# A change to a kernel

A Trainium2 kernel in Tile for eight cores. Each change is traced through the code before it is run; then its result is given, and at the end why.

## The inputs

From the reference program:

~~~python
D_MODEL = 1024
BATCH = 1
SEQ = 1024
DEPTH = 2
GRID_W = 64
CTX_LEN = 256
HEAD_DIM = 64
D_CONV = 512
CONV_K = 31
NA_HEADS = 8
NA_MAX_ROWS = 8
NA_COLS = 16
WA_HEADS = 8
WA_KV_HEADS = 2
WA_WINDOW = 128
WA_BLOCK = 128
ROPE_BASE = 10000.0
EPS = 1e-6
D_NA = NA_HEADS * HEAD_DIM
D_WA = WA_HEADS * HEAD_DIM
D_WA_KV = WA_KV_HEADS * HEAD_DIM
SPLIT_SIZES = (2 * D_CONV, D_CONV, D_NA, D_NA, D_NA, D_NA, D_WA, D_WA_KV, D_WA_KV, D_WA, 3 * D_MODEL)
D_IN = sum(SPLIT_SIZES)
SPLIT_POINTS = tuple(int(v) for v in np.cumsum(SPLIT_SIZES)[:-1])
SPLIT_STARTS = (0,) + SPLIT_POINTS
kernel_name = 'hybrid_conv_natten_swa_prefix_dit_block'
_drawn_inputs = setup_float32
def setup_float32(seed: int = 0) -> dict:
    key = jax.random.key(0)
    ks = jax.random.split(key, 24)
    L = DEPTH
    def nrm(k, shape, s):
        return jax.random.normal(k, shape, jnp.float32) * s
    return {
        'x': nrm(ks[0], (BATCH, SEQ, D_MODEL), 1.0),
        'c': nrm(ks[1], (BATCH, D_MODEL), 1.0),
        'ctx': nrm(ks[2], (BATCH, CTX_LEN, D_MODEL), 1.0),
        'c_ctx': nrm(ks[3], (D_MODEL,), 1.0),
        'norm_g': 1.0 + nrm(ks[4], (L, D_MODEL), 0.02),
        'w_ada': nrm(ks[5], (L, D_MODEL, 3 * D_MODEL), 0.5 * D_MODEL ** -0.5),
        'b_ada': nrm(ks[6], (L, 3 * D_MODEL), 0.02),
        'w_in': nrm(ks[7], (L, D_MODEL, D_IN), D_MODEL ** -0.5),
        'conv_w': nrm(ks[8], (L, CONV_K, D_CONV), CONV_K ** -0.5),
        'conv_b': nrm(ks[9], (L, D_CONV), 0.02),
        'cln_g': 1.0 + nrm(ks[10], (L, D_CONV), 0.02),
        'cln_b': nrm(ks[11], (L, D_CONV), 0.02),
        'w_proj_a': nrm(ks[12], (L, D_CONV, D_MODEL), D_CONV ** -0.5),
        'na_q_norm': 1.0 + nrm(ks[13], (L, HEAD_DIM), 0.02),
        'na_k_norm': 1.0 + nrm(ks[14], (L, HEAD_DIM), 0.02),
        'na_rpb': nrm(ks[15], (L, NA_HEADS, 2 * NA_MAX_ROWS - 1, 2 * NA_COLS - 1), 0.1),
        'w_proj_b': nrm(ks[16], (L, D_NA, D_MODEL), D_NA ** -0.5),
        'wa_q_norm': 1.0 + nrm(ks[17], (L, HEAD_DIM), 0.02),
        'wa_k_norm': 1.0 + nrm(ks[18], (L, HEAD_DIM), 0.02),
        'wa_sink': nrm(ks[19], (L, WA_HEADS), 1.0),
        'w_proj_c': nrm(ks[20], (L, D_WA, D_MODEL), D_WA ** -0.5),
        'w_o': nrm(ks[21], (L, D_MODEL, D_MODEL), D_MODEL ** -0.5),
    }
def setup_float32(seed=0):
    import zlib
    import numpy as np
    out = dict(_drawn_inputs(seed))
    spreads = {}
    factors = {'ctx': 4.247,
     'norm_g': 8.0,
     'b_ada': 5.991,
     'conv_b': 8.0,
     'cln_g': 8.0,
     'cln_b': 8.0,
     'na_q_norm': 8.0,
     'na_k_norm': 8.0,
     'na_rpb': 8.0,
     'wa_q_norm': 8.0,
     'wa_k_norm': 8.0,
     'wa_sink': 8.0}
    for name, (base, spread) in spreads.items():
        noise = np.random.default_rng([zlib.crc32(name.encode()), seed]).standard_normal(out[name].shape)
        drawn = base * np.exp(spread * noise) if base else spread * noise
        out[name] = jnp.asarray(drawn.astype(out[name].dtype))
    for name, factor in factors.items():
        out[name] = (out[name] * factor).astype(out[name].dtype)
    return out
def setup_inputs():
    return {k: jnp.asarray(v).astype(jnp.bfloat16) for k, v in setup_float32(0).items()}
~~~

## The kernel

This version passes the check below. Parts that the changes do not touch are left out, as marked.

~~~python
import contextlib
import numpy as np
import ml_dtypes
import concourse.bass as bass
from concourse import mybir
BF = mybir.dt.bfloat16
F16 = mybir.dt.float16
F32 = mybir.dt.float32
AF = mybir.ActivationFunctionType
OP = mybir.AluOpType
AX = mybir.AxisListType
ALL8 = ("core_a", "core_b", "hbm")
NEG = -1e30
EPS = 1e-6
ST = dict(glu=0, agate=1024, nq=1536, nk=2048, nv=2560, ngate=3072, wq=3584, wkv=4096, wgate=4352, merge=4864)
def input_shard_spec():
    return {
        "x": (None, ALL8, None),
        "ctx": (None, ALL8, None),
        "w_ada": (None, None, ALL8),
        "b_ada": (None, ALL8),
    }
def _tables():
    bf = ml_dtypes.bfloat16
    P = np.arange(128)
# ... lines 26 to 65 left out
    masks = np.concatenate([nam[:, :, ::-1], wam, np.zeros((8, 128, 256))], axis=2).astype(bf)
    return consts, cs, masks
def kernel(tc, ins, outs):
# ... lines 69 to 73 left out
    fpad = [nc.dram_tensor(f"fpad{l}", (8, 832), BF) for l in range(2)]
# ... lines 75 to 78 left out
    RG = [list(range(8))]
    w_in = ins["w_in"]
    with contextlib.ExitStack() as es:
        pool = lambda name, bufs: es.enter_context(tc.sbuf_pool(name=name, bufs=bufs))
        one = pool("one", 1)
        wring = pool("wring", 4)
        xtp = pool("xtp", 2)
        sm = pool("sm", 2)
        pp = pool("pp", 2)
        dgp = pool("dgp", 3)
        mmp = es.enter_context(tc.psum_pool(name="mmp", bufs=3))
# ... lines 90 to 92 left out
        def mmps():
            return mmp.tile([128, 512], F32, name="mm", tag="mm")
        def bigps():
            return spp.tile([128, 1024], F32, name="S", tag="S")
        def ptps(dt=F16):
            return ptp.tile([128, 1024], dt, name="ptps", tag="ptps")
        def wchunk(src, tag=None, after=None):
            w = tag if tag is not None and not isinstance(tag, str) else one.tile([128, 8, 512], BF, name="wx", tag=tag) if tag else wring.tile([128, 8, 512], BF, name="w", tag="w")
            if after is not None:
                nc.vector.tensor_copy(w[0:1, 0, 0:1], after)
            kk, n = src.shape[0] // 128, src.shape[1]
            v = (w if isinstance(w, bass.AP) else w[:]).rearrange("p a b -> p (a b)")[:, 0:kk * n].rearrange("p (k n) -> p k n", n=n)
            nc.sync.dma_start(out=v, in_=src.rearrange("(k p) n -> p k n", p=128))
            return v
        def broadcast(cc, i, dst, src):
            cc.remote_dma_broadcast_einops(dst, src, remote_sem=cc.sems[i], repeat="R p f -> S p R f")
            cc.wait_inc(cc.sems[i], 16, acquire=[dst])
        def rsqrt(out, src):
            n, f = src.shape[0], src.shape[1]
            v = one.tile([128, 160], F32, name="nv")[0:n, 0:f]
            a = one.tile([128, 160], F32, name="na")[0:n, 0:f]
            b = one.tile([128, 160], F32, name="nb")[0:n, 0:f]
            I32 = mybir.dt.int32
            nc.vector.tensor_scalar(v, src, EPS, None, op0=OP.add)
            nc.vector.tensor_scalar(a.bitcast(I32), v.bitcast(I32), 1, None, op0=OP.logical_shift_right)
            nc.vector.tensor_scalar(b.bitcast(I32), a.bitcast(I32), -1.0, float(0x5F3759DF), op0=OP.mult, op1=OP.add)
            for it in range(2):
                nc.vector.tensor_tensor(a, b, b, op=OP.mult)
                nc.vector.scalar_tensor_tensor(a, v, -0.5, a, op0=OP.mult, op1=OP.mult)
                nc.vector.scalar_tensor_tensor(out if it else b, a, 1.5, b, op0=OP.add, op1=OP.mult)
        epst = one.tile([128, 1], F32, name="epst")
        nc.vector.memset(epst[:], EPS)
        def rsqrt_act(out, src):
            n, f = src.shape[0], src.shape[1]
            v = one.tile([128, 160], F32, name="nv")[0:n, 0:f]
            nc.scalar.activation(v, src, AF.Sqrt, bias=epst[0:n, :])
            nc.vector.reciprocal(out, v)
        warm = one.tile([128, 1], F32, name="warm")
        nc.vector.memset(warm[:], 0.0)
        nc.scalar.activation(warm[:], warm[:], AF.Tanh)
        cst = one.tile([128, 15 * 128], BF, name="cst")
        Rc = one.tile([16, 128], BF, name="Rc")
        R1a = one.tile([22, 128], BF, name="R1a")
        R1b = one.tile([32, 128], BF, name="R1b")
        xt_in = one.tile([128, 1024], BF, name="xt_in", tag="vn")
        cx_in = one.tile([32, 1024], BF, name="cx_in", tag="qn")
# ... lines 139 to 141 left out
        def adachunk(l):
            w = wring.tile([128, 8, 512], BF, name="w", tag="w")
            nc.sync.dma_start(out=w[:, :, 0:384], in_=ins["w_ada"][l].rearrange("(k p) n -> p k n", p=128))
            return w
# ... lines 146 to 154 left out
        everyE = one.tile([128, 10, 4, 62], F16, name="everyE")
        nc.vector.memset(everyE[:], 0.0)
        fpts = []
        for l in range(2):
            fpt = dgp.tile([128, 16, 128], BF, name="dg", tag="dg")[0:8].rearrange("p a b -> p (a b)")[:, 0:1408].rearrange("p (a b) -> p a b", b=64)
            nc.vector.memset(fpt, 0.0)
            fpts.append(fpt)
        sk1 = one.tile([1, 16], BF, name="sk1")
        sk4 = one.tile([4, 2], BF, name="sk4")
        R2 = one.tile([62, 512], BF, name="R2", tag="ax")
# ... lines 165 to 169 left out
        bias = [one.tile([128, 2, 896], BF, name=f"bias{i}") for i in range(2)]
        for i in range(2):
            nc.vector.memset(bias[i][:, :, 0:256], 0.0)
        id16 = one.tile([128, 128], F16, name="id16")
        nc.vector.tensor_copy(id16[:], ident)
        cols = one.tile([128, 70], F32, name="cols")
# ... lines 176 to 178 left out
        th = sm.tile([128, 16], F32, name="th")
        nc.scalar.activation(th[:], cols[:, 0:16], AF.Tanh, scale=0.5)
        nc.scalar.activation(warm[:], th[:, 0:1], AF.Sqrt, bias=epst[:], scale=0.0)
        cc2 = sm.tile([128, 16], F32, name="cc2")
        nc.vector.scalar_tensor_tensor(cc2[:], th[:], 1.0, cols[:, 0:16], op0=OP.add, op1=OP.mult)
        csl = one.tile([128, 8, 4], F16, name="csl")
# ... lines 185 to 189 left out
        msend = one.tile([128, 2, 6], F32, name="msend")
        mall = one.tile([128, 2, 8, 6], F32, name="mall")
        mod = one.tile([128, 2, 2, 24], F32, name="mod")
        amul = one.tile([128, 2, 2, 8], F32, name="amul")
        hgate = one.tile([128, 2, 2, 8], F32, name="hgate")
        def ada(l, wada):
            mps = mmps()
            for t in range(3):
                for k in range(8):
                    nc.tensor.matmul(mps[:, t * 4:t * 4 + 4], wada[:, k, t * 128:(t + 1) * 128], csl[:, k, :], start=(k == 0), stop=(k == 7))
            msv = msend[:, l].rearrange("p (a s) -> p a s", s=2)
            mpv = mps[:, 0:12].rearrange("p (a s) -> p a s", s=4)
            nc.vector.tensor_tensor(msv, mpv[:, :, 0:2], cols[:, 16 + 3 * l:19 + 3 * l].unsqueeze(2).to_broadcast([128, 3, 2]), op=OP.add)
            nc.vector.tensor_tensor(msv, msv, mpv[:, :, 2:4], op=OP.add)
        def mods(l):
            mv = mall[:, l].rearrange("p r (t s) -> p s r t", t=3)
            eng = nc.gpsimd
            for s in range(2):
                eng.tensor_copy(mod[:, l, s, :].rearrange("p (r t) -> p r t", t=3), mv[:, s])
                eng.tensor_scalar(hgate[:, l, s], mod[:, l, s, 16:24], 0.5, None, op0=OP.mult)
                eng.tensor_scalar(amul[:, l, s], mod[:, l, s, 8:16], 1.0, None, op0=OP.add)
                eng.tensor_tensor(amul[:, l, s], amul[:, l, s], cols[:, 22 + 8 * l:30 + 8 * l], op=OP.mult)
        everyK = one.tile([128, 8, 800], F16, name="everyK", tag="everyK")
        everyL = one.tile([128, 8, 800], F16, name="everyL", tag="everyL")
        everyV = one.tile([128, 8, 800], F16, name="everyV", tag="everyV")
# ... lines 215 to 217 left out
        for r, nm in ((24, "na_q_norm"), (26, "na_k_norm"), (28, "wa_q_norm"), (30, "wa_k_norm")):
            nc.gpsimd.dma_start(out=R1b[r:r + 2, :].rearrange("p (h d) -> p h d", h=2), in_=ins[nm][:, :].unsqueeze(1).to_broadcast([2, 2, 64]))
        for r, nm in ((0, "conv_b"), (8, "cln_g"), (16, "cln_b")):
            nc.gpsimd.dma_start(out=R1b[r:r + 8, :], in_=ins[nm][:, :].rearrange("l (k p) -> (l k) p", p=128))
        xT = xtp.tile([128, 8, 160], F32, name="xT0", tag="xT")
        sq = one.tile([128, 8, 160], BF, name="sq", tag="sq")
# ... lines 224 to 240 left out
        def norm_stat(sq, st, k):
            nc.tensor.matmul(st[:, 0:160], o1024, sq[:, k, :], start=(k == 0), stop=(k == 7))
# ... lines 243 to 245 left out
        wnk0 = wchunk(w_in[0, :, ST["nk"]:ST["nk"] + 512])
        mods(0)
        cs = one.tile([128, 256], F32, name="cs")
        nc.sync.dma_start(out=cs[:], in_=cs_d[bass.ds(pid, 1), :, :].rearrange("o p f -> (o p) f"))
        masks = one.tile([128, 1280], BF, name="masks")
        nc.sync.dma_start(out=masks[:], in_=masks_d[bass.ds(pid, 1), :, :].rearrange("o p f -> (o p) f"))
        cosb = cs[:, 0:128].unsqueeze(1)
        sinb = cs[:, 128:256].unsqueeze(1)
        cw = one.tile([128, 4, 62], BF, name="cw")
        skx = one.tile([128, 2, 18], F32, name="skx")
        def colvecs():
            ps = ptps(BF)
            nc.tensor.transpose(ps[:, 0:32], R1b[:, :], ident[0:32, 0:32])
            nc.vector.tensor_copy(cols[:, 38:70], ps[:, 0:32])
            nc.vector.tensor_scalar(cols[:, 46:62], cols[:, 46:62], 0.25, None, op0=OP.mult)
        def taps():
            ps = ptps(BF)
            for t in range(4):
                nc.tensor.transpose(ps[:, t * 62:(t + 1) * 62], R2[:, t * 128:(t + 1) * 128], ident[0:62, 0:62])
            nc.vector.tensor_scalar(cw[:].rearrange("p t a -> p (t a)"), ps[:, 0:248], 0.5, None, op0=OP.mult)
            mps = mmps()
            nc.tensor.matmul(mps[:, 0:16], ones[0:1, :], sk1[:], start=True, stop=True)
            nc.tensor.matmul(mps[:, 16:18], sel[0:4, :], sk4[:], start=True, stop=True)
            nc.vector.tensor_copy(skx[:, 0], mps[:, 0:18])
            nc.vector.tensor_scalar(skx[:, 1], mps[:, 0:18], -1.0, None, op0=OP.mult)
            for l in range(2):
                fpr = one.tile([8, 22, 64], BF, name=f"fpr{l}", tag=("qw", "gates")[l])
                nc.vector.tensor_copy(fpr[:], fpts[l][:, ::-1, ::-1])
                nc.gpsimd.dma_start(out=fpad[l][:, :].rearrange("h (a b) -> h a b", b=64), in_=fpr[:, bass.ds(nback * 2, 13), :])
        def bufof(t):
            return bias[(0, 1, 2, 0)[t]]
        def load_bias(l, t):
            bt = bufof(t)
            src = bass.AP(tensor=fpad[l], offset=48 + 1664 * t, ap=[[1, 128], [832, 2], [1, 640]])
            nc.gpsimd.dma_start(out=bt[:, :, 256:896], in_=src)
        def mask_bias(t):
            bt = bufof(t)
            nc.gpsimd.tensor_tensor(bt[:, :, 256:896], bt[:, :, 256:896], masks[:, 0:640].unsqueeze(1).to_broadcast([128, 2, 640]), op=OP.add)
        TAPS = (16, 15)
        def build_dg(l, t, c):
            d = dgp.tile([128, 16, 128], BF, name="dg", tag="dg")
            n, a = TAPS[c], 31 * l + 16 * c
            nc.gpsimd.tensor_tensor(d[:, 0:n, :], ident.unsqueeze(1).to_broadcast([128, n, 128]),
                                    cw[:, t, a:a + n].unsqueeze(2).to_broadcast([128, n, 128]), op=OP.mult)
            return d
        dgs = {}
        for l in range(2):
            full = l == 0
            NT = 160 if full else 128
            if not full:
                everyK = one.tile([128, 8, 800], F16, name="everyK1", tag="everyK")
                everyV = one.tile([128, 8, 800], F16, name="everyV1", tag="everyV")
# ... lines 298 to 301 left out
            rr = sm.tile([128, 160], F32, name="rr")
            rsqrt_act(rr[:], nst[:, 0:160])
            xn = one.tile([128, 8, 160], F32, name="xn", tag="raw")
            h = one.tile([128, 8, 160], F16, name="h")
            hd_ = xn if full else h
            if full:
                hlo = one.tile([128, 8, 160], F16, name="hlo", tag="hlo")
            for k0 in (0, 4):
                nc.vector.tensor_tensor(xn[:, k0:k0 + 4], xT[:, k0:k0 + 4], rr[:].unsqueeze(1).to_broadcast([128, 4, 160]), op=OP.mult)
                for k in range(k0, k0 + 4):
                    nc.vector.tensor_scalar(hd_[:, k, 0:128], xn[:, k, 0:128], amul[:, l, 0, k:k + 1], mod[:, l, 0, k:k + 1], op0=OP.mult, op1=OP.add)
                    nc.scalar.activation(hd_[:, k, 128:160], xn[:, k, 128:160], AF.Identity, bias=mod[:, l, 1, k:k + 1], scale=amul[:, l, 1, k:k + 1])
                    if full:
                        nc.scalar.copy(h[:, k, :], xn[:, k, :])
                        nc.vector.tensor_tensor(hlo[:, k, :], xn[:, k, :], h[:, k, :], op=OP.subtract)
            def gemm(w, cos, nt, lo=False):
                ps = mmps()
                hs = [h, hlo] if lo and full else [h]
                for i, co in enumerate(cos):
                    for hi, hx in enumerate(hs):
                        for k in range(8):
                            st, sp = k == 0 and hi == 0, k == 7 and hi == len(hs) - 1
                            for o, c, m in ([(0, co[0], 64), (64, co[1], 64)] if isinstance(co, tuple) else [(0, co, 128)]):
                                nc.tensor.matmul(ps[o:o + m, i * nt:(i + 1) * nt], w[:, k, c:c + m], hx[:, k, 0:nt], start=st, stop=sp)
                return ps[:, 0:len(cos) * nt]
            def groups(n, nt):
                g = 2 if nt == 160 else 4
                return [list(range(a, min(a + g, n))) for a in range(0, n, g)]
            def v3(ap, nt):
                return ap.rearrange("p (n t) -> p n t", t=nt)
            def norm_tiles():
                return (one.tile([128, 8, 160], F32, name="raw", tag="raw"), one.tile([128, 8, 160], F16, name="sqa", tag="sq"))
            def norm_collect(tl, ps, t0, n, nt, gcol):
                raw, sqa = tl
                nc.scalar.activation(sqa[:, t0:t0 + n, 0:nt], v3(ps, nt), AF.Square, scale=0.125)
                nc.scalar.activation(raw[:, t0:t0 + n, 0:nt], v3(ps, nt), AF.Identity, scale=gcol)
            def split(hi, lo, src):
                nc.scalar.copy(hi, src)
                nc.vector.tensor_tensor(lo, src, hi, op=OP.subtract)
            def norm_rs(tl, nt, n):
                st = mmps()
                for t in range(n):
                    nc.tensor.matmul(st[0:16, 0:nt], statm[:, t, :], tl[1][:, t, 0:nt], start=(t == 0), stop=(t == n - 1))
                rh = sm.tile([16, 160], F32, name="rh")
                rsqrt_act(rh[:, 0:nt], st[0:16, 0:nt])
                hl = sm.tile([64, 160], BF, name="hl")
                nc.vector.memset(hl[:], 0.0)
                nc.vector.tensor_copy(hl[0:16, 0:nt], rh[:, 0:nt])
                nc.vector.tensor_tensor(hl[32:48, 0:nt], rh[:, 0:nt], hl[0:16, 0:nt], op=OP.subtract)
                return hl
            def norm_scale(tl, hl, nt, g):
                rb = mmps()
                for i, t in enumerate(g):
                    nc.tensor.matmul(rb[:, i * nt:(i + 1) * nt], bcm[0:64, t, :], hl[:, 0:nt], start=True, stop=True)
                rv = tl[0][:, g[0]:g[-1] + 1, 0:nt]
                nc.vector.tensor_tensor(rv, rv, v3(rb[:, 0:len(g) * nt], nt), op=OP.mult)
            def rope(src, hi, lo, n):
# ... lines 359 to 362 left out
                t2 = sm.tile([128, 4, 128], F32, name="rt2", tag="tb")
                nc.vector.tensor_tensor(t2[:, 0:n], v3(rp[:, 0:n * 128], 128), sinb.to_broadcast([128, n, 128]), op=OP.mult)
                nc.vector.tensor_tensor(src, src, cosb.to_broadcast([128, n, 128]), op=OP.mult)
                if full:
                    nc.vector.tensor_tensor(src, src, t2[:, 0:n], op=OP.add)
                    split(hi, lo, src)
                else:
                    nc.vector.tensor_tensor(hi, src, t2[:, 0:n], op=OP.add)
            def to_parts(hi, lo, src):
                if full:
                    split(hi, lo, src)
                else:
                    nc.scalar.copy(hi, src)
            def wsl(nm, n=512, o=0, tag=None, after=None):
                return wchunk(w_in[l, :, ST[nm] + o:ST[nm] + o + n], tag, after)
            NK = 10 if full else 5
            sndK = one.tile([128, 10, 160], F16, name="sndK", tag="snd")
            sndV = one.tile([128, 5, 160], F16, name="sndV", tag="sndV")
            tk = norm_tiles()
            w = wnk0 if full else wsl("nk")
            for g in groups(4, 160):
                ps = gemm(w, [t * 128 for t in g], 160, True)
                if full and g[0] == 0:
                    colvecs()
                norm_collect(tk, ps, g[0], len(g), 160, cols[:, 64 + l:65 + l])
            wkv = wsl("wkv", 256, after=gate_ap if full else None)
            norm_collect(tk, gemm(wkv, [0], 160, True), 4, 1, 160, cols[:, 68 + l:69 + l])
            hlk = norm_rs(tk, 160, 5)
            if full:
                taps()
                for i in range(3):
                    dgs[0, i // 2, i % 2] = build_dg(0, i // 2, i % 2)
            w = wsl("nv", after=gate_ap if full else None)
            load_bias(l, 0)
            load_bias(l, 1)
            nc.scalar.copy(sndV[:, 0:2, :].rearrange("p n t -> p (n t)"), gemm(w, [0, 128], 160))
            nc.scalar.copy(sndV[:, 2:4, :].rearrange("p n t -> p (n t)"), gemm(w, [256, 384], 160))
            nc.scalar.copy(sndV[:, 4, :], gemm(wkv, [128], 160))
            broadcast(cc, 2 if full else 1, everyV[:], sndV[:].rearrange("p n t -> p (n t)"))
            if full:
                wb_, wa_ = wsl("glu", 512, 512), wsl("glu", tag="mg")
            else:
                wb_, wa_ = glu1, wsl("glu", tag="kw")
            ao = one.tile([128, 4, 160], F16, name="ao", tag="ao")
            def glu(g):
                psb = gemm(wb_, [t * 128 for t in g], NT)
                tb = sm.tile([128, 512], F32, name="tb")
                n = len(g) * NT
                nc.scalar.activation(tb[:, 0:n], psb, AF.Tanh, scale=0.5)
                psa = gemm(wa_, [t * 128 for t in g], NT)
                nc.vector.scalar_tensor_tensor(ao[:, g[0]:g[-1] + 1, 0:NT], v3(tb[:, 0:n], NT), 1.0, v3(psa, NT), op0=OP.add, op1=OP.mult)
            ggs = groups(4, NT)
            for g in ggs:
                glu(g)
            sE = one.tile([128, 4, 62], F16, name="sE")
            nc.gpsimd.tensor_copy(sE[:, :, 0:15], ao[:, :, 0:15])
            nc.gpsimd.tensor_copy(sE[:, :, 15:30], ao[:, :, 113:128])
            if full:
                nc.gpsimd.tensor_copy(sE[:, :, 30:62], ao[:, :, 128:160])
            else:
                nc.gpsimd.memset(sE[:, :, 30:62], 0.0)
            broadcast(cc, 3 if full else 2, everyE[:, 1:9].rearrange("p r n t -> p r (n t)"), sE[:].rearrange("p n t -> p (n t)"))
            for g in groups(5, 160):
                norm_scale(tk, hlk, 160, g)
            raw = tk[0]
            to_parts(sndK[:, 0:4, :], sndK[:, 5:9, :], raw[:, 0:4, :])
            to_parts(sndK[:, 4, :], sndK[:, 9, :], raw[:, 4, :])
            rope(raw[:, 4:5, 0:128], sndK[:, 4:5, 0:128], sndK[:, 9:10, 0:128], 1)
            broadcast(cc, 1 if full else 0, everyK[:], sndK[:, 0:5].rearrange("p n t -> p (n t)"))
            if full:
                broadcast(cc, 5, everyL[:], sndK[:, 5:10].rearrange("p n t -> p (n t)"))
            ax = one.tile([128, 4, 220], F16, name="ax", tag="ax")
            nc.gpsimd.tensor_copy(ax[:, :, 15:143], ao[:, :, 0:128])
            if full:
                nc.gpsimd.tensor_copy(ax[:, :, 173:205], ao[:, :, 128:160])
            mask_bias(0)
            mask_bias(1)
            evK = everyK[:].rearrange("p r (n t) -> p r n t", t=160)
            evL = everyL[:].rearrange("p r (n t) -> p r n t", t=160)
            evV = everyV[:].rearrange("p r (n t) -> p r n t", t=160)
            qn = one.tile([128, 8, 160], F16, name="qn", tag="qn")
            qw = one.tile([128, 8, 160], F16, name="qw", tag="qw")
            qg = one.tile([128, 2], F32, name="qg")
            nc.vector.tensor_scalar(qg[:, 0:1], cols[:, 62 + l:63 + l], 0.125, None, op0=OP.mult)
            nc.vector.tensor_scalar(qg[:, 1:2], cols[:, 66 + l:67 + l], 0.125, None, op0=OP.mult)
            gates = one.tile([128, 12, 160], F16, name="gates", tag="gates")
            gw = {}
            fg = [[0, 1], [2, 3]]
            pre = not full
            def gate(bi, g):
                if bi not in gw:
                    gw[bi] = wsl(("agate", "ngate", "wgate")[bi])
                ps = gemm(gw[bi], [t * 128 for t in g], NT)
                n = len(g) * NT
                tb = sm.tile([128, 512], F32, name="tb")
                nc.scalar.activation(tb[:, 0:n], ps, AF.Tanh, scale=0.5)
                nc.vector.scalar_tensor_tensor(gates[:, 4 * bi + g[0]:4 * bi + g[-1] + 1, 0:NT], v3(tb[:, 0:n], NT), 1.0, v3(ps, NT), op0=OP.add, op1=OP.mult)
            nc.scalar.activation(warm[:], ao[:, 3, 0:1], AF.Sqrt, bias=epst[:], scale=0.0)
            tq = norm_tiles()
            w = wsl("nq", tag="kw" if full else None)
            for g in ggs:
                norm_collect(tq, gemm(w, [t * 128 for t in g], NT, True), g[0], len(g), NT, qg[:, 0:1])
            w = wsl("wq", tag=None if full else "mg")
            for g in ggs:
                norm_collect(tq, gemm(w, [(64 * t, 256 + 64 * t) for t in g], NT, True), 4 + g[0], len(g), NT, qg[:, 1:2])
            hlq = norm_rs(tq, NT, 8)
            vc = one.tile([128, 5, 256], F16, name="vc", tag="hlo")
            nc.vector.tensor_copy(vc[:].rearrange("p i (r t) -> p r i t", t=32), evV[:, :, :, 128:160])
            vn = one.tile([128, 7, 512], F16, name="vn", tag="vn")
            vw = one.tile([128, 5, 128], F16, name="vw")
# ... lines 473 to 477 left out
            for q0 in range(0, 28, 8):
                if q0 % 16 == 0:
                    pv16 = spp.tile([128, 2048], F16, name="S16", tag="S")
# ... lines 481 to 489 left out
            for i in range(5):
                src = evV[:, bass.ds(w0 + i, 1), 4, 0:128].rearrange("p o t -> p (o t)") if i < 3 else vc[:, 4, (i - 3) * 128:(i - 2) * 128]
                nc.tensor.transpose(ps[:, i * 128:(i + 1) * 128], src, id16[:, :])
            nc.vector.tensor_copy(vw[:].rearrange("p b c -> p (b c)"), ps[:, 0:640])
            if pre:
                for g in fg:
                    gate(0, g)
            raw = tq[0]
            for g in groups(8, NT):
                norm_scale(tq, hlq, NT, g)
            to_parts(qw[:, 0:4, 0:NT], qw[:, 4:8, 0:NT], raw[:, 4:8, 0:NT])
            to_parts(qn[:, 0:4, 0:NT], qn[:, 4:8, 0:NT], raw[:, 0:4, 0:NT])
            rope(raw[:, 4:8, 0:128], qw[:, 0:4, 0:128], qw[:, 4:8, 0:128], 4)
            kw = one.tile([128, 5, 8, 128], F16, name="kw", tag="kw")
            kww = one.tile([128, 3, 2, 128], F16, name="kww")
            for t in range(4):
                nc.gpsimd.tensor_copy(kw[:, :, t], evK[:, bass.ds(b0, 5), t, 0:128])
                if full:
                    nc.gpsimd.tensor_copy(kw[:, :, 4 + t], evL[:, bass.ds(b0, 5), t, 0:128])
            nc.gpsimd.tensor_copy(kww[:, :, 0], evK[:, bass.ds(w0, 3), 4, 0:128])
            if full:
                nc.gpsimd.tensor_copy(kww[:, :, 1], evL[:, bass.ds(w0, 3), 4, 0:128])
            vx = one.tile([128, 6400], BF, name="vx", tag="everyV")
            del bias[2:]
            bias.append(vx[:, 4096:5888].rearrange("p (e f) -> p e f", e=2))
            nc.gpsimd.memset(bias[2][:, :, 0:256], 0.0)
            load_bias(l, 2)
            mask_bias(2)
            TW = [(0, 0), (4, 0), (0, 4)] if full else [(0, 0)]
            lf = everyE[:, bass.ds(pid, 1)].rearrange("p o n t -> p (o n) t")
# ... lines 520 to 525 left out
            br = [one.tile([128, 4, 160], F16, name=f"br{i}") for i in range(3)]
            ac = one.tile([128, 4, 160], F16, name="ac", tag="ao")
            st_ = {}
            def conv(t):
                ps = mmps()
                NW = 190 if full else 128
                for a in range(31):
                    c = a // 16
                    if a % 16 == 0 and (l, t, c) not in dgs:
                        dgs[l, t, c] = build_dg(l, t, c)
                    nc.tensor.matmul(ps[:, 0:NW], dgs[l, t, c][:, a % 16, :], ax[:, t, a:a + NW], start=(a == 0), stop=(a == 30))
                cb = cols[:, 38 + 4 * l + t:39 + 4 * l + t]
                nc.scalar.activation(ac[:, t, 0:128], ps[:, 0:128], AF.Identity, bias=cb)
                if full:
                    nc.scalar.activation(ac[:, t, 128:160], ps[:, 158:190], AF.Identity, bias=cb)
            pend = []
            def flush():
                while pend:
                    predg(pend.pop(0))
            def predg(i):
                t, c = i // 2, i % 2
                if i < 8 and (l, t, c) not in dgs:
                    dgs[l, t, c] = build_dg(l, t, c)
            def ln_mean():
                ps = mmps()
                for t in range(4):
                    nc.tensor.matmul(ps[:, 0:NT], o512, ac[:, t, 0:NT], start=(t == 0), stop=(t == 3))
                cen = one.tile([128, 4, 160], F32, name="cen", tag="raw")
                nc.vector.tensor_tensor(cen[:, :, 0:NT], ac[:, :, 0:NT], ps[:, 0:NT].unsqueeze(1).to_broadcast([128, 4, NT]), op=OP.subtract)
                sqc = one.tile([128, 4, 160], F16, name="sqc", tag="sq")
                nc.scalar.activation(sqc[:, :, 0:NT], cen[:, :, 0:NT], AF.Square)
                st_["cen"], st_["sqc"] = cen, sqc
            def ln_var():
# ... lines 559 to 562 left out
                rl = sm.tile([128, 160], F32, name="rr")
                rsqrt(rl[:, 0:NT], ps[:, 0:NT])
                nc.gpsimd.tensor_tensor(cen[:, :, 0:NT], cen[:, :, 0:NT], rl[:, 0:NT].unsqueeze(1).to_broadcast([128, 4, NT]), op=OP.mult)
                z = one.tile([128, 4, 160], F32, name="z", tag="hlo")
                for t in range(4):
                    nc.gpsimd.tensor_scalar(z[:, t, 0:NT], cen[:, t, 0:NT], cols[:, 46 + 4 * l + t:47 + 4 * l + t], cols[:, 54 + 4 * l + t:55 + 4 * l + t], op0=OP.mult, op1=OP.add)
                tz = one.tile([128, 4, 160], F32, name="tz", tag="sq")
# ... lines 570 to 573 left out
            mg = one.tile([128, 4096], F16, name="mg", tag="mg")[:, 0:3840].rearrange("p (n t) -> p n t", t=160)
            mw = {}
            def merge(j, g):
                if j not in mw:
                    mw[j] = wsl("merge", 512, 512 * j)
                ps = gemm(mw[j], [t * 128 for t in g], NT)
                nc.scalar.activation(mg[:, 4 * j + g[0]:4 * j + g[-1] + 1, 0:NT], v3(ps, NT), AF.Tanh, scale=0.5)
            mgv = mg.rearrange("p (b m) t -> p b m t", b=3)
            wp = {}
            def projw(b):
                if b not in wp:
                    wp[b] = wchunk(ins[("w_proj_a", "w_proj_b", "w_proj_c")[b]][l], vx[:, 0:4096].rearrange("p (a b) -> p a b", b=512) if full and b == 0 else None)
                return wp[b]
            def proj_ab(m):
                ps = mmps()
                for i in range(2):
                    for k in range(4):
                        nc.tensor.matmul(ps[:, i * NT:(i + 1) * NT], projw(i)[:, k, m * 128:(m + 1) * 128], br[i][:, k, 0:NT], start=(k == 0), stop=(k == 3))
                yt = sm.tile([128, 2, 160], F32, name="yt")
                nc.vector.scalar_tensor_tensor(yt[:, :, 0:NT], mgv[:, 0:2, m, 0:NT], 1.0, v3(ps[:, 0:2 * NT], NT), op0=OP.add, op1=OP.mult)
                if m == 0:
                    st_["yab"] = one.tile([128, 8, 160], F32, name="yab", tag="raw")
                nc.gpsimd.tensor_tensor(st_["yab"][:, m, 0:NT], yt[:, 0, 0:NT], yt[:, 1, 0:NT], op=OP.add)
            def proj_c(m):
                ps = mmps()
                for i in range(2):
                    for k in range(4):
                        nc.tensor.matmul(ps[:, i * NT:(i + 1) * NT], projw(2)[:, k, (m + i) * 128:(m + i + 1) * 128], br[2][:, k, 0:NT], start=(k == 0), stop=(k == 3))
                yt = sm.tile([128, 2, 160], F32, name="yt")
                nc.vector.scalar_tensor_tensor(yt[:, :, 0:NT], mgv[:, 2, m:m + 2, 0:NT], 1.0, v3(ps[:, 0:2 * NT], NT), op0=OP.add, op1=OP.mult)
                eng = nc.gpsimd if m in (0, 4) else nc.vector
                eng.tensor_tensor(y[:, m:m + 2, 0:NT], yt[:, :, 0:NT], st_["yab"][:, m:m + 2, 0:NT], op=OP.add)
            c_g = 1.3 if full else 1.1
            G = lambda bi: [((lambda g=g: gate(bi, g)), c_g) for g in fg]
            M = lambda j: [((lambda g=g: merge(j, g)), c_g) for g in fg]
            def cv(t):
                return [(lambda: (conv(t), pend.extend([2 * t + 3, 2 * t + 4]), flush() if st_.get("nb") else None), 3.5 if full else 2.3)]
            if pre:
                fill = G(1) + M(0) + G(2) + cv(1) + M(1) + cv(2) + cv(3)
                for fn, _ in cv(0):
                    fn()
            else:
                fill = cv(0) + G(0) + G(1) + M(0) + cv(1) + G(2) + cv(2) + M(1) + cv(3)
            fill += [(ln_mean, 0.5)] + M(2) + [(ln_var, 0.5)] + M(3) + M(4) + M(5)
            if full:
                def ada1():
                    ada(1, adachunk(1))
                    broadcast(cc, 4, mall[:, 1], msend[:, 1])
                fill += [(ada1, 1.5)]
            fill += [((lambda m=m: proj_ab(m)), 0.8) for m in range(8)]
            steps = []
            def attn(kind):
                A = {}
                lo, n = (0, 896) if kind == 0 else (128, 640)
                nb = n // 128
                Q = qn if kind == 0 else qw
                def begin():
                    A["sums"] = sm.tile([128, 8], F32, name="sums")
                    A["nm"] = sm.tile([128, 8], F32, name="nmx")
                def scores(t):
                    if t == 0:
                        begin()
                    Ss = [bigps(), bigps()]
                    for part in range(3 if kind == 0 else 2):
                        for ti, (oq, ok) in enumerate(TW):
                            for e in range(2):
                                pb = slice(64 * e, 64 * e + 64)
                                q = Q[pb, oq + t, 0:128]
                                if kind == 0:
                                    o, rhs = ((slice(0, 512), kw[pb, 0:4, ok + t, :]), (slice(512, 640), kw[pb, 4, ok + t, :]),
                                              (slice(640, 896), (evL if ok else evK)[pb, :, t, 128:160]))[part]
                                else:
                                    o, rhs = ((slice(128, 512), kww[pb, :, 1 if ok else 0, :]), (slice(512, 768), (evL if ok else evK)[pb, :, 4, 128:160]))[part]
                                nc.tensor.matmul(Ss[e][:, o], q, rhs, start=(ti == 0), stop=(ti == len(TW) - 1))
                    for e in range(2):
                        hd = 2 * t + e if kind == 0 else t + 4 * e
                        sf = pp.tile([128, 896], F32, name="sf", tag="sf")
                        nm = A["nm"][:, hd:hd + 1]
                        if kind == 0:
                            nc.vector.tensor_tensor_reduce(sf[:, 0:n], bufof(t)[:, e, ::-1], Ss[e][:, lo:lo + n], -1.0, 1e30, OP.add, OP.min, nm)
                        else:
                            nc.vector.tensor_tensor_reduce(sf[:, 0:n], masks[:, 640:1280], Ss[e][:, lo:lo + n], -1.0, skx[:, 1, l * 8 + hd:l * 8 + hd + 1], OP.add, OP.min, nm)
                        P = pp.tile([128, 896], F16, name="P", tag="P")
                        nc.scalar.activation(P[:, 0:n], sf[:, 0:n], AF.Exp, bias=nm, scale=-1.0, accum_out=A["sums"][:, hd:hd + 1])
                        A["P", t, e] = P
                    if kind == 0 and t == 0:
                        load_bias(l, 3)
                        mask_bias(3)
                        st_["nb"] = 1
                        flush()
                def ptrans(t, e):
                    pt = ptps()
                    for b in range(nb):
                        nc.tensor.transpose(pt[:, b * 128:(b + 1) * 128], A["P", t, e][:, b * 128:(b + 1) * 128], id16[:, :])
                    PT = pp.tile([128, 896], F16, name="PT", tag="PT")
                    if e == 0:
                        nc.vector.tensor_copy(PT[:, 0:n], pt[:, 0:n])
                    else:
                        nc.scalar.copy(PT[:, 0:n], pt[:, 0:n])
                    A["PT", t, e] = PT
                def pv(t, e):
                    if t == 0 and e == 0:
                        A["O"] = mmps()
                    hd = 2 * t + e if kind == 0 else t + 4 * e
                    for b in range(nb):
                        rhs = vn[:, b, hd * 64:hd * 64 + 64] if kind == 0 else vw[:, b, e * 64:e * 64 + 64]
                        nc.tensor.matmul(A["O"][:, hd * 64:hd * 64 + 64], A["PT", t, e][:, b * 128:(b + 1) * 128], rhs, start=(b == 0), stop=(b == nb - 1))
                def finish():
                    sums, O = A["sums"], A["O"]
                    if kind == 1:
                        es_ = sm.tile([128, 8], F32, name="es")
                        nc.vector.tensor_tensor(es_[:], A["nm"][:], skx[:, 0, l * 8:l * 8 + 8], op=OP.add)
                        nc.scalar.activation(es_[:], es_[:], AF.Exp)
                        nc.vector.tensor_tensor(sums[:], sums[:], es_[:], op=OP.add)
                    ri = sm.tile([128, 8], F32, name="ri")
                    nc.vector.reciprocal(ri[:], sums[:])
                    On = sm.tile([128, 512], F16, name="On")
                    nc.vector.scalar_tensor_tensor(On[:].rearrange("p (h d) -> p h d", d=64), O[:].rearrange("p (h d) -> p h d", d=64), 0.5,
                                                   ri[:].unsqueeze(2).to_broadcast([128, 8, 64]), op0=OP.mult, op1=OP.mult)
                    A["On"] = On
                def finish2():
                    pt = ptps()
                    for t in range(4):
                        nc.tensor.transpose(pt[:, t * 128:(t + 1) * 128], A["On"][:, t * 128:(t + 1) * 128], id16[:, :])
                    nc.vector.tensor_tensor(br[1 + kind][:, :, 0:128], v3(pt[:, 0:512], 128), gates[:, 4 + 4 * kind:8 + 4 * kind, 0:128], op=OP.mult)
                def cscores(gq):
                    S = bigps()
# ... lines 701 to 707 left out
                    nm = sm.tile([128, 1], F32, name="nm")
# ... lines 709 to 711 left out
                    P = pp.tile([128, 896], F16, name="P", tag="P")
                    sc = sm.tile([128, 1], F32, name="sc")
                    nc.scalar.activation(P[:, 0:256], S[:, 0:256], AF.Exp, bias=nm[:], accum_out=sc[:])
                    if kind == 1:
                        ec = sm.tile([128, 1], F32, name="ec")
                        nc.scalar.activation(ec[:], skx[:, 0, 16 + gq:17 + gq], AF.Exp, bias=nm[:])
                        nc.vector.tensor_tensor(sc[:], sc[:], ec[:], op=OP.add)
                    rc = sm.tile([128, 1], F32, name="rc")
                    nc.vector.reciprocal(rc[:], sc[:])
                    P2 = pp.tile([128, 256], F16, name="P2", tag="P2")
                    nc.vector.tensor_scalar(P2[:], P[:, 0:256], rc[:], 0.5, op0=OP.mult, op1=OP.mult)
                    A["P2", gq] = P2
                def cpv(gq):
# ... lines 725 to 729 left out
                    PT = pp.tile([128, 896], F16, name="PT", tag="PT")
# ... lines 731 to 736 left out
                def cfinish():
                    Onc = sm.tile([32, 512], F16, name="Onc")
                    nc.vector.tensor_copy(Onc[:], A["Oc"][0:32, :])
                    A["Onc"] = Onc
                def cfinish2():
                    pt = ptps()
                    for t in range(4):
                        nc.tensor.transpose(pt[:, t * 32:(t + 1) * 32], A["Onc"][:, t * 128:(t + 1) * 128], id16[0:32, 0:32])
                    nc.vector.tensor_tensor(br[1 + kind][:, :, 128:160], v3(pt[:, 0:128], 32), gates[:, 4 + 4 * kind:8 + 4 * kind, 128:160], op=OP.mult)
# ... lines 746 to 767 left out
            for fn, wt in sched:
                fn()
                acc += wt
                while fill and spent + 0.5 * fill[0][1] < work * acc / tot:
                    f, c = fill.pop(0)
                    f()
                    spent += c
            for f, c in fill:
                f()
            y = one.tile([128, 8, 160], F16, name="y", tag="qn")
            for m in range(0, 8, 2):
                proj_c(m)
            if full:
                nc.scalar.activation(warm[:], y[:, 7, 0:1], AF.Sqrt, bias=epst[:], scale=0.0)
                mods(1)
                for i in range(3):
                    dgs[1, i // 2, i % 2] = build_dg(1, i // 2, i % 2)
                xT2 = xtp.tile([128, 8, 160], F32, name="xT1", tag="xT")
                sq = one.tile([128, 8, 160], BF, name="sq", tag="sq")
                nst = mmps()
            else:
                xb = one.tile([128, 8, 128], BF, name="xb", tag="hlo")
                so = one.tile([128, 4, 256], BF, name="so", tag="snd")
                fin01 = one.tile([128, 2, 8, 256], BF, name="fin01", tag="everyK")
                fin23 = one.tile([128, 2, 8, 256], BF, name="fin23", tag="everyV")
                fin = [fin01[:, 0], fin01[:, 1], fin23[:, 0], fin23[:, 1]]
                es2.close()
                cc = es2.enter_context(tc.collective(replica_groups=RG, sems=4, shared_outs=[f.rearrange("p r f -> p (r f)") for f in fin]))
            prev = None
            if full:
                glu1 = wchunk(w_in[1, :, ST["glu"] + 512:ST["glu"] + 1024], "everyL")
            wos = [wchunk(ins["w_o"][l, :, 512 * j:512 * (j + 1)]) for j in range(2)]
            for j in range(2):
                w = wos[j]
                for mi in range(0, 4, 2):
# ... lines 803 to 807 left out
                    for i in range(2):
                        m = m0 + i
                        dst = xT2 if full else xb
                        nc.vector.scalar_tensor_tensor(dst[:, m, 0:128], ps[:, i * NT:i * NT + 128], hgate[:, l, 0, m:m + 1], xT[:, m, 0:128], op0=OP.mult, op1=OP.add)
                        if full:
                            nc.vector.scalar_tensor_tensor(xT2[:, m, 128:160], ps[:, i * NT + 128:i * NT + 160], hgate[:, l, 1, m:m + 1], xT[:, m, 128:160], op0=OP.mult, op1=OP.add)
                    if full:
                        nc.scalar.activation(sq[:, m0:m0 + 2], xT2[:, m0:m0 + 2], AF.Square)
                        if prev is not None:
                            for i in range(2):
                                norm_stat(sq, nst, prev + i)
# ... lines 819 to 833 left out
~~~

## The check

Each version is built for the chip and then run in the instruction-level simulator with its race detector on. The run must end, and the outputs must be finite and agree with the reference within bounds. A version can fail by a data race, a semaphore race, a deadlock, NaN or inf, wrong values, a read of memory that it has not written, or a refusal by the build. The simulator fills memory that was never written with NaN and refuses most reads of bytes that still belong to an earlier tile. Tile gives a tile its slot at its first write; tiles of one tag take their slots in the order in which the code first writes them, while other ready work may be reordered; a deadlock over slots is found when the kernel is built. The race detector takes semaphore waits and drains, with what follows from them, as order. Queue order serves between TensorE's matmuls and transposes, except in the row-tile case below; on another engine it does not order a compute instruction's write after an earlier compute instruction's read, whatever the distance. It also counts as data races, when nothing orders them, two engines on one PSUM bank and 32-partition quadrant, reads included; two matmuls from different row tiles of one tiling mode into one bank and quadrant; and two Pool instructions in which different Q7 cores both read or both write the same 16 partitions, the cores being counted from each operand's start partition. A wait on an engine's compute instruction covers its earlier compute instructions. Most reads of SBUF or PSUM bytes last written under another tensor's name are refused, padding included.

## Change 1, to the kernel above

~~~diff
--- before.py
+++ after.py
@@ -96,10 +96,10 @@
             return spp.tile([128, 1024], F32, name="S", tag="S")
         def ptps(dt=F16):
             return ptp.tile([128, 1024], dt, name="ptps", tag="ptps")
-        def wchunk(src, tag=None, after=None):
+        def wchunk(src, tag=None, after=None, eng=nc.vector):
             w = tag if tag is not None and not isinstance(tag, str) else one.tile([128, 8, 512], BF, name="wx", tag=tag) if tag else wring.tile([128, 8, 512], BF, name="w", tag="w")
             if after is not None:
-                nc.vector.tensor_copy(w[0:1, 0, 0:1], after)
+                eng.tensor_copy(w[0:1, 0, 0:1], after)
             kk, n = src.shape[0] // 128, src.shape[1]
             v = (w if isinstance(w, bass.AP) else w[:]).rearrange("p a b -> p (a b)")[:, 0:kk * n].rearrange("p (k n) -> p k n", n=n)
             nc.sync.dma_start(out=v, in_=src.rearrange("(k p) n -> p k n", p=128))
@@ -272,15 +272,17 @@
                 fpr = one.tile([8, 22, 64], BF, name=f"fpr{l}", tag=("qw", "gates")[l])
                 nc.vector.tensor_copy(fpr[:], fpts[l][:, ::-1, ::-1])
                 nc.gpsimd.dma_start(out=fpad[l][:, :].rearrange("h (a b) -> h a b", b=64), in_=fpr[:, bass.ds(nback * 2, 13), :])
+            load_bias(0, 0)
+            load_bias(0, 1)
         def bufof(t):
             return bias[(0, 1, 2, 0)[t]]
         def load_bias(l, t):
             bt = bufof(t)
             src = bass.AP(tensor=fpad[l], offset=48 + 1664 * t, ap=[[1, 128], [832, 2], [1, 640]])
             nc.gpsimd.dma_start(out=bt[:, :, 256:896], in_=src)
-        def mask_bias(t):
+        def mask_bias(t, eng=nc.gpsimd):
             bt = bufof(t)
-            nc.gpsimd.tensor_tensor(bt[:, :, 256:896], bt[:, :, 256:896], masks[:, 0:640].unsqueeze(1).to_broadcast([128, 2, 640]), op=OP.add)
+            eng.tensor_tensor(bt[:, :, 256:896], bt[:, :, 256:896], masks[:, 0:640].unsqueeze(1).to_broadcast([128, 2, 640]), op=OP.add)
         TAPS = (16, 15)
         def build_dg(l, t, c):
             d = dgp.tile([128, 16, 128], BF, name="dg", tag="dg")
@@ -310,7 +312,7 @@
                 nc.vector.tensor_tensor(xn[:, k0:k0 + 4], xT[:, k0:k0 + 4], rr[:].unsqueeze(1).to_broadcast([128, 4, 160]), op=OP.mult)
                 for k in range(k0, k0 + 4):
                     nc.vector.tensor_scalar(hd_[:, k, 0:128], xn[:, k, 0:128], amul[:, l, 0, k:k + 1], mod[:, l, 0, k:k + 1], op0=OP.mult, op1=OP.add)
-                    nc.scalar.activation(hd_[:, k, 128:160], xn[:, k, 128:160], AF.Identity, bias=mod[:, l, 1, k:k + 1], scale=amul[:, l, 1, k:k + 1])
+                    nc.gpsimd.tensor_scalar(hd_[:, k, 128:160], xn[:, k, 128:160], amul[:, l, 1, k:k + 1], mod[:, l, 1, k:k + 1], op0=OP.mult, op1=OP.add)
                     if full:
                         nc.scalar.copy(h[:, k, :], xn[:, k, :])
                         nc.vector.tensor_tensor(hlo[:, k, :], xn[:, k, :], h[:, k, :], op=OP.subtract)
@@ -373,13 +375,13 @@
                     split(hi, lo, src)
                 else:
                     nc.scalar.copy(hi, src)
-            def wsl(nm, n=512, o=0, tag=None, after=None):
-                return wchunk(w_in[l, :, ST[nm] + o:ST[nm] + o + n], tag, after)
+            def wsl(nm, n=512, o=0, tag=None, after=None, eng=nc.vector):
+                return wchunk(w_in[l, :, ST[nm] + o:ST[nm] + o + n], tag, after, eng)
             NK = 10 if full else 5
             sndK = one.tile([128, 10, 160], F16, name="sndK", tag="snd")
             sndV = one.tile([128, 5, 160], F16, name="sndV", tag="sndV")
             tk = norm_tiles()
-            w = wnk0 if full else wsl("nk")
+            w = wnk0 if full else wnk1
             for g in groups(4, 160):
                 ps = gemm(w, [t * 128 for t in g], 160, True)
                 if full and g[0] == 0:
@@ -390,11 +392,7 @@
             hlk = norm_rs(tk, 160, 5)
             if full:
                 taps()
-                for i in range(3):
-                    dgs[0, i // 2, i % 2] = build_dg(0, i // 2, i % 2)
             w = wsl("nv", after=gate_ap if full else None)
-            load_bias(l, 0)
-            load_bias(l, 1)
             nc.scalar.copy(sndV[:, 0:2, :].rearrange("p n t -> p (n t)"), gemm(w, [0, 128], 160))
             nc.scalar.copy(sndV[:, 2:4, :].rearrange("p n t -> p (n t)"), gemm(w, [256, 384], 160))
             nc.scalar.copy(sndV[:, 4, :], gemm(wkv, [128], 160))
@@ -402,7 +400,9 @@
             if full:
                 wb_, wa_ = wsl("glu", 512, 512), wsl("glu", tag="mg")
             else:
-                wb_, wa_ = glu1, wsl("glu", tag="kw")
+                wb_, wa_ = glu1, wsl("glu")
+            wnq = wsl("nq", tag="kw" if full else None)
+            wwq = wsl("wq", tag=None if full else "mg")
             ao = one.tile([128, 4, 160], F16, name="ao", tag="ao")
             def glu(g):
                 psb = gemm(wb_, [t * 128 for t in g], NT)
@@ -431,12 +431,17 @@
             broadcast(cc, 1 if full else 0, everyK[:], sndK[:, 0:5].rearrange("p n t -> p (n t)"))
             if full:
                 broadcast(cc, 5, everyL[:], sndK[:, 5:10].rearrange("p n t -> p (n t)"))
+            gw = {0: wsl("agate", after=sndK[0:1, 0, 0:1], eng=nc.gpsimd)}
+            if full:
+                for i in range(3):
+                    dgs[0, i // 2, i % 2] = build_dg(0, i // 2, i % 2)
             ax = one.tile([128, 4, 220], F16, name="ax", tag="ax")
             nc.gpsimd.tensor_copy(ax[:, :, 15:143], ao[:, :, 0:128])
             if full:
                 nc.gpsimd.tensor_copy(ax[:, :, 173:205], ao[:, :, 128:160])
-            mask_bias(0)
-            mask_bias(1)
+            if full:
+                mask_bias(0, nc.vector)
+                mask_bias(1, nc.vector)
             evK = everyK[:].rearrange("p r (n t) -> p r n t", t=160)
             evL = everyL[:].rearrange("p r (n t) -> p r n t", t=160)
             evV = everyV[:].rearrange("p r (n t) -> p r n t", t=160)
@@ -446,7 +451,6 @@
             nc.vector.tensor_scalar(qg[:, 0:1], cols[:, 62 + l:63 + l], 0.125, None, op0=OP.mult)
             nc.vector.tensor_scalar(qg[:, 1:2], cols[:, 66 + l:67 + l], 0.125, None, op0=OP.mult)
             gates = one.tile([128, 12, 160], F16, name="gates", tag="gates")
-            gw = {}
             fg = [[0, 1], [2, 3]]
             pre = not full
             def gate(bi, g):
@@ -459,10 +463,10 @@
                 nc.vector.scalar_tensor_tensor(gates[:, 4 * bi + g[0]:4 * bi + g[-1] + 1, 0:NT], v3(tb[:, 0:n], NT), 1.0, v3(ps, NT), op0=OP.add, op1=OP.mult)
             nc.scalar.activation(warm[:], ao[:, 3, 0:1], AF.Sqrt, bias=epst[:], scale=0.0)
             tq = norm_tiles()
-            w = wsl("nq", tag="kw" if full else None)
+            w = wnq
             for g in ggs:
                 norm_collect(tq, gemm(w, [t * 128 for t in g], NT, True), g[0], len(g), NT, qg[:, 0:1])
-            w = wsl("wq", tag=None if full else "mg")
+            w = wwq
             for g in ggs:
                 norm_collect(tq, gemm(w, [(64 * t, 256 + 64 * t) for t in g], NT, True), 4 + g[0], len(g), NT, qg[:, 1:2])
             hlq = norm_rs(tq, NT, 8)
@@ -491,10 +495,6 @@
                 src = evV[:, bass.ds(w0 + i, 1), 4, 0:128].rearrange("p o t -> p (o t)") if i < 3 else vc[:, 4, (i - 3) * 128:(i - 2) * 128]
                 nc.tensor.transpose(ps[:, i * 128:(i + 1) * 128], src, id16[:, :])
             nc.vector.tensor_copy(vw[:].rearrange("p b c -> p (b c)"), ps[:, 0:640])
-            if pre:
-                for g in fg:
-                    gate(0, g)
-            raw = tq[0]
             for g in groups(8, NT):
                 norm_scale(tq, hlq, NT, g)
             to_parts(qw[:, 0:4, 0:NT], qw[:, 4:8, 0:NT], raw[:, 4:8, 0:NT])
@@ -609,7 +609,7 @@
             def cv(t):
                 return [(lambda: (conv(t), pend.extend([2 * t + 3, 2 * t + 4]), flush() if st_.get("nb") else None), 3.5 if full else 2.3)]
             if pre:
-                fill = G(1) + M(0) + G(2) + cv(1) + M(1) + cv(2) + cv(3)
+                fill = G(0) + G(1) + M(0) + G(2) + cv(1) + M(1) + cv(2) + cv(3)
                 for fn, _ in cv(0):
                     fn()
             else:
@@ -617,6 +617,7 @@
             fill += [(ln_mean, 0.5)] + M(2) + [(ln_var, 0.5)] + M(3) + M(4) + M(5)
             if full:
                 def ada1():
+                    st_["wnk1"] = wchunk(w_in[1, :, ST["nk"]:ST["nk"] + 512], "kw")
                     ada(1, adachunk(1))
                     broadcast(cc, 4, mall[:, 1], msend[:, 1])
                 fill += [(ada1, 1.5)]
@@ -661,6 +662,11 @@
                         mask_bias(3)
                         st_["nb"] = 1
                         flush()
+                    if kind == 0 and t == 3 and full:
+                        for i in range(2):
+                            load_bias(1, i)
+                        for i in range(2):
+                            mask_bias(i)
                 def ptrans(t, e):
                     pt = ptps()
                     for b in range(nb):
@@ -795,6 +801,8 @@
                 cc = es2.enter_context(tc.collective(replica_groups=RG, sems=4, shared_outs=[f.rearrange("p r f -> p (r f)") for f in fin]))
             prev = None
             if full:
+                wnk1 = st_["wnk1"]
+            if full:
                 glu1 = wchunk(w_in[1, :, ST["glu"] + 512:ST["glu"] + 1024], "everyL")
             wos = [wchunk(ins["w_o"][l, :, 512 * j:512 * (j + 1)]) for j in range(2)]
             for j in range(2):
~~~

### Trace

1. Hunks in order.
 - `wchunk`: new `eng`, used for the one-element gate copy into `w`.
 - `taps`: `load_bias(0, 0)` and `load_bias(0, 1)` added (`fpad[0]` to `bias[0..1]`).
 - `mask_bias`: new `eng`.
 - Modulation of columns 128:160: from ScalarE activation to GpSimd `tensor_scalar`.
 - `wsl`: passes `eng`.
 - `w = wnk0 if full else wnk1`.
 - After `taps()`: three `build_dg` and both `load_bias(l, ..)` removed.
 - Layer 1 `glu` chunk from tag "kw" to the ring; `wnq`, `wwq` fetched early.
 - `gw` made early with agate, gated on `sndK`; three `build_dg` placed there; masks 0 and 1 on VectorE in layer 0 only.
 - Old `gw = {}` removed; `nq`, `wq` fetches replaced by names.
 - Before the `norm_scale(tq, ..)` loop: four lines removed, `if pre: ... gate(0, g)` and `raw = tq[0]`.
 - `fill` for `pre` gains `G(0)`.
 - `ada1` fetches `wnk1` under tag "kw".
 - `scores` at kind 0, t 3, layer 0: loads and masks of layer 1 bias.
 - `wnk1` bound at the layer's end.

2. `wchunk` and `wsl`. The default `eng=nc.vector` is evaluated where `nc` exists. The new use is `eng.tensor_copy(w[0:1, 0, 0:1], after)` with `after=sndK[0:1, 0, 0:1]`, F16 in SBUF to BF in SBUF on GpSimd. The Trainium skill's GPSIMD page bars PSUM operands and lists `tensor_copy` among GpSimd's operations, and neither operand is in PSUM. `sndK[:, 0:4, :]` is written by `to_parts` above the call. The DMA that follows overwrites that element and is ordered by Tile.

3. Bias loads. `taps` calls `load_bias` before its definition in the text, but `taps()` runs inside the layer loop, after the `def`. The `fpad[l]` DMA writes stand in the loop just above, so layer 0 reads follow them. Layer 1: `load_bias(1, 0)` targets `bias[0]`, which `bufof(3)` also names. At t = 3 the loop `for e in range(2)` reads `bufof(3)` before the new block, so the write after read is recorded in that order. `bias[1]` was last read at t = 1. `fpad[1]` was written in `taps`. Layer 1 then needs no masks on `bias[0]` and `bias[1]` before its attention, since `mask_bias(i)` ran in layer 0. The columns 0:256 are kept from the memset. This holds.

4. GpSimd modulation: `hd_[:, k, 128:160]`, `xn` and the [128,1] operands `amul`, `mod` are all SBUF, F32 in layer 0 and F16 output in layer 1. Legal, and the same arithmetic.

5. Weight rings. Layer 1 `wnk1` takes "kw" after layer 0's `kw`, whose readers are `scores` of kind 0. Those readers wait on nothing from `wnk1`; `ada` uses a different chunk from `wring`. Whether the fetch can be emitted ahead of the last `scores(3)` depends on the left-out schedule, but the read of `kw` needs no tile that `wnk1` holds back. In layer 1 the next "kw" is `kw` itself, after `wnk1`'s `gemm` readers. `wwq` on "mg" in layer 1 follows layer 0's `mg`. Nothing found here.

6. The removed `raw = tq[0]`. The question: what does `raw` name afterwards? The last printed binding before it is `raw = tk[0]`, set before the K sends. The left-out lines 473 to 477 and 481 to 489 stood between the two bindings; they are unchanged, and in the passing version their binding, if any, was overridden. On the printed lines `raw` is `tk[0]`.
 So `norm_scale(tq, hlq, NT, g)` scales `tq[0]`, and then `to_parts(qw[:, 0:4, 0:NT], qw[:, 4:8, 0:NT], raw[:, 4:8, 0:NT])` reads the K tile.

7. What lies in `tk[0]`, layer 0: `norm_collect(tk, ..)` writes t 0..1, 2..3 and 4, five of eight blocks. `raw[:, 4:8]` thus includes blocks 5, 6, 7, never written under this tile. If it ever ran, that would be an unwritten read, or a read of bytes held under `xn`'s name. But the slot question comes first.

8. Slots of tag "raw" in `one`, bufs 1. Order of first writes: `xn`, `tk[0]`, `tq[0]`, `cen`, and so on. `tq[0]` is first written by `nc.scalar.activation(raw[:, t0:t0 + n, 0:nt], ..)` in the first `norm_collect(tq, ..)`. The slot is free only when all accessors of `tk[0]` are done. These now include the two `to_parts` and `rope(raw[:, 4:8, 0:128], ..)`, all later in the code.

9. Could the scheduler run those late accessors first? The two `to_parts` need `qw` and `qn`, so reordering alone may carry them. `rope` is different: it reads `rp[:, 0:n * 128]`, n = 4, that is 512 columns, and does `nc.vector.tensor_tensor(src, src, cosb...)`, a read and write of `tk[0]`. The line that makes `rp` is left out; a 512-column F32 tile fits the `mmps` shape, so the "mm" tag is likely but unseen.

10. With `mm` as the tag, 3 slots in code order. First trip: `gemm(wnq, [0, 128])` fills slot 0; its `norm_collect` needs `tq[0]`, so slot 0 is held. The second `nq` group holds slot 1, the first `wq` group slot 2, the second `wq` group finds none. `norm_rs` with its `st` and four `norm_scale` tiles `rb` come next in the tag, then `rp`. `rp` cannot get a slot before they do, they wait on `tq[0]`, and `tq[0]` waits for `rope` on `tk[0]`. The cycle closes on layer 0's first trip.

11. Is there another path that does not need the `rp` line? The `sq` tag is also shared: `tq[1]` is written beside `tq[0]`, but `tk[1]` is free early, so nothing more hangs there. If no slot cycle closed, the reads of blocks 5 to 7 in step 7 would be next met, in the simulator. Either way the version does not get correct q values: q would be made from K data.

12. Remaining places. `G(0)` in the `pre` fill writes `gates` 0..3 before its use in the left-out `ln_var` or later, being first in the list. The removed `gw = {}` is replaced by an earlier `gw`, so `gate` finds key 0.

13. Weighing. Everything except the lost rebinding closes. The stale `raw` makes an older tile of a one-slot tag be used after a newer one is first written, so the newer waits for the older's release and the older's users wait behind the newer's `mm` tiles. That is found when the kernel is built, ahead of the unwritten read that would follow in simulation. The forecast is a deadlock, with the read of unwritten bytes as the alternative.

Verdict before the run: it deadlocks (chance of passing: 3 in 100).

### Result

The version deadlocked.

~~~text
concourse.bass_interp.DeadlockException: Deadlock detected!
Tile qg_2707 (needed by I-2708, InstTensorScalarPtr from kernel.py::451) is waiting for a slot of tag 'qg' (without tag= or offset=, a tile's tag is its name) of pool 'one' (bufs=1); all of that tag's slots are held by qg_641.
Tile hl_2829 (needed by I-2830, InstMemset from kernel.py::350) is waiting for a slot of tag 'hl' (without tag= or offset=, a tile's tag is its name) of pool 'sm' (bufs=2); all of that tag's slots are held by hl_2543, hl_865.
Tile vc_869 (needed by I-870, InstTensorCopy from kernel.py::474) is waiting for a slot of tag 'hlo' of pool 'one' (bufs=1); all of that tag's slots are held by hlo_289.
Tile raw_646 (needed by I-682, InstActivation from kernel.py::339) is waiting for a slot of tag 'raw' (without tag= or offset=, a tile's tag is its name) of pool 'one' (bufs=1); all of that tag's slots are held by raw_326.
Tile mm_785 (needed by I-786, InstMatmult from kernel.py::327) is waiting for a slot of tag 'mm' (without tag= or offset=, a tile's tag is its name) of pool 'mmp' (bufs=3); all of that tag's slots are held by mm_648, mm_683, mm_718.
Tile w_1425 (needed by I-1426, InstDMACopy from kernel.py::105) is waiting for a slot of tag 'w' (without tag= or offset=, a tile's tag is its name) of pool 'wring' (bufs=4); all of that tag's slots are held by w_1179, w_1287, w_514, w_625.
Tile vx_955 (needed by I-956, InstMemset from kernel.py::515) is waiting for a slot of tag 'everyV' of pool 'one' (bufs=1); all of that tag's slots are held by everyV_191.
If the tiles on a line above must be live at the same time, raise bufs= for their tag or give some of them another tag.
Core 0, ins I-787, InstMatmult from kernel.py::327 deadlocked waiting for instruction I-786, InstMatmult from kernel.py::327 to start in instruction I-787
Core 0, ins I-788, InstMatmult from kernel.py::327 deadlocked waiting for instruction I-786, InstMatmult from kernel.py::327 to start in instruction I-788
[cut]
~~~

## Trying a fix

Steps 6 to 10 found it. raw_646 is `tq[0]`, waiting for tag 'raw' held by raw_326, `tk[0]`, which late readers keep. mm_648, mm_683 and mm_718 then hold all three 'mm' slots, so mm_785 waits. `raw = tq[0]` must return before `to_parts`.

~~~diff
--- before.py
+++ after.py
@@ -496,4 +496,5 @@
                 nc.tensor.transpose(ps[:, i * 128:(i + 1) * 128], src, id16[:, :])
             nc.vector.tensor_copy(vw[:].rearrange("p b c -> p (b c)"), ps[:, 0:640])
+            raw = tq[0]
             for g in groups(8, NT):
                 norm_scale(tq, hlq, NT, g)
~~~

`tk[0]` again ends with the K sends, so `tq[0]` gets the slot and the 'mm' tiles drain. Both layers are served by the one line, and no tile is added. The remaining risk is the change's own: `wnk1` in tag 'kw' beside the last `scores`, and `G(0)` ahead of `G(1)` and `G(2)` before `finish2`, both under a left-out schedule. Neither shows a cycle or a late write on the printed lines. Chance of passing: 90 in 100.

The patched version passed the check.

The run confirms that the returned binding removes the cycle, and that no second fault shows in the check; it was not run on a chip. The patch cures the fault, adds no order beyond what q needs, and gives up no part of the change. `wnk1` in tag 'kw' and `G(0)` in the fill passed only together with the rest. The late readers of `tk[0]` are printed; the argument of steps 9 and 10 that `rope` among them cannot run before `tq[0]` is written rests on the slot of `rp`, whose line is left out.

## Why change 1 failed

The deciding rule, from the statement of the check: Tile gives a tile its slot at its first write, and tiles of one tag are first written in code order. A later tile of a one-slot tag therefore waits until the earlier one has no accessor left.

Before the change, the binding just above the `norm_scale` loop ended the use of `tk[0]` with the K sends, so `tq[0]` could follow it.

On a chip. The build stops while the instructions are being ordered, so no program exists and nothing reaches a chip.

The trace in hindsight. Step 6 decided it by following the name `raw` past the deleted line, and steps 8 and 10 named the slot cycle. The message bears out step 10's count of the "mm" tiles.

The link through `rp` in steps 9 and 10 rested on a left-out line, and the printed message names no reader of the K tile, so that link stays likely. The unwritten blocks of step 7 and the wrong q of step 11 were never reached; the restored line removes both. The pass of the patched version settles, for the simulator, the doubt over `wnk1` in step 5.

To carry over. When a hunk deletes a block, check each assignment inside it for later uses of that name: a stale tile handle of a one-slot tag keeps the older tile alive past the place where the newer one is first written.
